# A change to a kernel

A Trainium2 kernel in raw Bass for eight cores. Each change is traced through the code before it is run; then its result is given, and at the end why.

## The reference

~~~python
import math
import jax, jax.numpy as jnp
from jax import lax
import numpy as np
D_MODEL = 2048
BATCH = 4
SEQ = 2048
DEPTH = 1
D_MIX = D_MODEL
ATTN_WIDTH = D_MIX // 2
GMLP_WIDTH = D_MIX - ATTN_WIDTH
ATTN_HEAD_DIM = 128
N_ATTN_HEADS = ATTN_WIDTH // ATTN_HEAD_DIM
DIFF_HALF = ATTN_HEAD_DIM // 2
ROPE_DIM = DIFF_HALF // 4
ROPE_THETA = 500000.0
N_GMLP_HEADS = 8
GMLP_HEAD_DIM = GMLP_WIDTH // N_GMLP_HEADS
CHUNK = 128
Q_BLOCK = 128
QK_WIDTH = N_ATTN_HEADS * 2 * DIFF_HALF
IN_WIDTH = 2 * QK_WIDTH + ATTN_WIDTH + 2 * GMLP_WIDTH
D_FF = 5632
CONV_WIDTH = 3
PLE_DIM = 256
EPS = 1e-6
kernel_name = "hybrid_diffattn_gmlp_convffn_encoder"
def rms_norm(x, g):
    xf = x.astype(jnp.float32)
    y = xf * lax.rsqrt(jnp.mean(xf * xf, axis=-1, keepdims=True) + EPS)
    return (y * g.astype(jnp.float32)).astype(x.dtype)
def layer_norm(x, g, b):
    xf = x.astype(jnp.float32)
    mu = jnp.mean(xf, axis=-1, keepdims=True)
    var = jnp.mean(jnp.square(xf - mu), axis=-1, keepdims=True)
    y = (xf - mu) * lax.rsqrt(var + EPS)
    return (y * g.astype(jnp.float32) + b.astype(jnp.float32)).astype(x.dtype)
def rope_tables(positions, dtype):
    inv_freq = ROPE_THETA ** (-jnp.arange(0, ROPE_DIM, 2, dtype=jnp.float32) / ROPE_DIM)
    ang = positions.astype(jnp.float32)[..., None] * inv_freq
    cos = jnp.cos(ang)[:, :, None, None, :].astype(dtype)
    sin = jnp.sin(ang)[:, :, None, None, :].astype(dtype)
    return cos, sin
def apply_partial_rope(t, cos, sin):
    half = ROPE_DIM // 2
    r1 = t[..., :half]
    r2 = t[..., half:ROPE_DIM]
    rotated = jnp.concatenate([r1 * cos - r2 * sin, r2 * cos + r1 * sin], axis=-1)
    return jnp.concatenate([rotated, t[..., ROPE_DIM:]], axis=-1)
def diff_attention(q, k, v, lam, lambda_init, g_subln):
    B, S = q.shape[0], q.shape[1]
    nb = S // Q_BLOCK
    scale = DIFF_HALF ** -0.5
    qb = q.reshape(B, nb, Q_BLOCK, N_ATTN_HEADS, 2, DIFF_HALF).transpose(1, 0, 2, 3, 4, 5)
    def block(qi):
        s = jnp.einsum('bqhcd,bkhcd->bhcqk', qi, k).astype(jnp.float32) * scale
        pr = jax.nn.softmax(s, axis=-1)
        a = pr[:, :, 0] - lam * pr[:, :, 1]
        return jnp.einsum('bhqk,bkhd->bqhd', a.astype(v.dtype), v)
    o = lax.map(block, qb)
    o = o.transpose(1, 0, 2, 3, 4).reshape(B, S, N_ATTN_HEADS, ATTN_HEAD_DIM)
    o = rms_norm(o, g_subln) * (1.0 - lambda_init)
    return o.reshape(B, S, ATTN_WIDTH)
def spatial_gating(u, v, ln_g, ln_b, w_s, b_s):
    B, S = u.shape[0], u.shape[1]
    u = jax.nn.gelu(u, approximate=False)
    v = layer_norm(jax.nn.gelu(v, approximate=False), ln_g, ln_b)
    vc = v.reshape(B, S // CHUNK, CHUNK, N_GMLP_HEADS, GMLP_HEAD_DIM)
    mixed = jnp.einsum('hpq,bcqhd->bcphd', w_s, vc) + b_s.T[None, None, :, :, None]
    return u * mixed.reshape(B, S, GMLP_WIDTH)
def conv_glu_ffn(x, w_up, conv_w, conv_b, w_down):
    h = x @ w_up
    hp = jnp.pad(h, ((0, 0), (1, 1), (0, 0)))
    h = hp[:, :-2] * conv_w[0] + hp[:, 1:-1] * conv_w[1] + hp[:, 2:] * conv_w[2] + conv_b
    g, u = jnp.split(h, 2, axis=-1)
    return (jax.nn.silu(g) * u) @ w_down
def setup_inputs(seed: int = 0) -> dict:
    key = jax.random.key(seed)
    ks = jax.random.split(key, 24)
    f32 = jnp.float32
    nrm = lambda k, shape, s: jax.random.normal(k, shape, f32) * s
    gain = lambda k, shape: 1.0 + 0.05 * jax.random.normal(k, shape, f32)
    L = DEPTH
    x = jax.random.normal(ks[0], (BATCH, SEQ, D_MODEL), f32)
    p = jax.random.normal(ks[1], (DEPTH, BATCH, SEQ, PLE_DIM), f32)
    positions = jnp.broadcast_to(jnp.arange(SEQ, dtype=jnp.int32), (BATCH, SEQ))
    return {
        "x": x,
        "p": p,
        "positions": positions,
        "g_mix": gain(ks[2], (L, D_MODEL)),
        "w_in": nrm(ks[3], (L, D_MODEL, IN_WIDTH), D_MODEL ** -0.5),
        "lambda_q1": nrm(ks[4], (L, DIFF_HALF), 0.1),
        "lambda_k1": nrm(ks[5], (L, DIFF_HALF), 0.1),
        "lambda_q2": nrm(ks[6], (L, DIFF_HALF), 0.1),
        "lambda_k2": nrm(ks[7], (L, DIFF_HALF), 0.1),
        "g_subln": gain(ks[8], (L, ATTN_HEAD_DIM)),
        "gmlp_ln_g": gain(ks[9], (L, GMLP_WIDTH)),
        "gmlp_ln_b": nrm(ks[10], (L, GMLP_WIDTH), 0.02),
        "w_spatial": nrm(ks[11], (L, N_GMLP_HEADS, CHUNK, CHUNK), CHUNK ** -0.5),
        "b_spatial": gain(ks[12], (L, N_GMLP_HEADS, CHUNK)),
        "w_out": nrm(ks[13], (L, D_MIX, D_MODEL), D_MIX ** -0.5),
        "g_ffn": gain(ks[14], (L, D_MODEL)),
        "w_up": nrm(ks[15], (L, D_MODEL, 2 * D_FF), D_MODEL ** -0.5),
        "conv_w": nrm(ks[16], (L, CONV_WIDTH, 2 * D_FF), CONV_WIDTH ** -0.5),
        "conv_b": nrm(ks[17], (L, 2 * D_FF), 0.02),
        "w_down": nrm(ks[18], (L, D_FF, D_MODEL), D_FF ** -0.5),
        "g_ple": gain(ks[19], (L, D_MODEL)),
        "w_ple_gate": nrm(ks[20], (L, D_MODEL, D_MODEL), D_MODEL ** -0.5),
        "w_ple_up": nrm(ks[21], (L, PLE_DIM, D_MODEL), PLE_DIM ** -0.5),
        "g_final": gain(ks[22], (D_MODEL,)),
    }
def reference(x, p, positions, g_mix, w_in, lambda_q1, lambda_k1, lambda_q2, lambda_k2,
              g_subln, gmlp_ln_g, gmlp_ln_b, w_spatial, b_spatial, w_out, g_ffn,
              w_up, conv_w, conv_b, w_down, g_ple, w_ple_gate, w_ple_up, g_final):
    B, S = x.shape[0], x.shape[1]
    cos, sin = rope_tables(positions, x.dtype)
    h = x
    for i in range(DEPTH):
        a = rms_norm(h, g_mix[i])
        z = a @ w_in[i]
        o0, o1, o2, o3 = QK_WIDTH, 2 * QK_WIDTH, 2 * QK_WIDTH + ATTN_WIDTH, 2 * QK_WIDTH + ATTN_WIDTH + GMLP_WIDTH
        q = z[..., :o0].reshape(B, S, N_ATTN_HEADS, 2, DIFF_HALF)
        k = z[..., o0:o1].reshape(B, S, N_ATTN_HEADS, 2, DIFF_HALF)
        v = z[..., o1:o2].reshape(B, S, N_ATTN_HEADS, ATTN_HEAD_DIM)
        gu = z[..., o2:o3]
        gv = z[..., o3:]
        q = apply_partial_rope(q, cos, sin)
        k = apply_partial_rope(k, cos, sin)
        lambda_init = 0.8 - 0.6 * math.exp(-0.3 * i)
        lam = (jnp.exp(jnp.sum(lambda_q1[i].astype(jnp.float32) * lambda_k1[i].astype(jnp.float32)))
               - jnp.exp(jnp.sum(lambda_q2[i].astype(jnp.float32) * lambda_k2[i].astype(jnp.float32)))
               + lambda_init)
        attn_out = diff_attention(q, k, v, lam, lambda_init, g_subln[i])
        gmlp_out = spatial_gating(gu, gv, gmlp_ln_g[i], gmlp_ln_b[i],
                                  w_spatial[i], b_spatial[i])
        mix = jnp.concatenate([attn_out, gmlp_out], axis=-1)
        h = h + mix @ w_out[i]
        h = h + conv_glu_ffn(rms_norm(h, g_ffn[i]), w_up[i], conv_w[i], conv_b[i], w_down[i])
        gate = jax.nn.sigmoid(rms_norm(h, g_ple[i]) @ w_ple_gate[i])
        h = h + (p[i] @ w_ple_up[i]) * gate
    return rms_norm(h, g_final)
~~~

## The kernel

This version passes the check below. Parts that the changes do not touch are left out, as marked.

~~~python
import itertools
import math
import types
from contextlib import ExitStack
import numpy as np
import concourse.bass as bass
import concourse.mybir as mybir
from concourse.bass_utils import run_bass_kernel_spmd
F32 = mybir.dt.float32
BF16 = mybir.dt.bfloat16
I32 = mybir.dt.int32
AF = mybir.ActivationFunctionType
# ... lines 13 to 15 left out
S = 2048
NOWN = 1024
DFF = 5632
EPS = 1e-6
# ... lines 20 to 31 left out
class Reg:
    __slots__ = ("w", "r", "name")
    def __init__(self, name=""):
        self.w = None
        self.r = {}
        self.name = name
class DSem:
    def __init__(self, sem):
        self.sem = sem
        self.cnt = 0
class Eng:
    def __init__(self, name):
        self.name = name
        self.items = []
        self.sem = None
        self.cnt = 0
# ... lines 48 to 50 left out
class Plan:
    def __init__(self, sems):
        self.pool = list(sems)
# ... lines 54 to 57 left out
    def new_dsem(self):
        d = DSem(self.newsem())
        self.dsems.append(d)
        return d
    def _waits(self, e, reads, writes):
        deps = {}
        def add(tok):
            if tok is None:
                return
            sem, val = tok
            k = id(sem)
            if k in deps:
                if deps[k][1] < val:
                    deps[k] = (sem, val)
            else:
                deps[k] = (sem, val)
# ... lines 74 to 80 left out
        for k, (sem, val) in deps.items():
# ... lines 82 to 86 left out
            waits.append((sem, val))
# ... lines 88 to 97 left out
    def op(self, en, fn, reads=(), writes=(), inc=True):
        e = self.E[en]
        if e.sem is None or (e.cnt >= EPOCH and not e.pending):
            e.sem = self.newsem()
            e.owned.add(id(e.sem))
            e.cnt = 0
        waits = self._waits(e, reads, writes)
        tok = (e.sem, e.cnt + 1)
        e.items.append((waits, _freeze(fn), ("inc", e.sem) if inc else None))
        if inc:
            e.cnt += 1
            e.pending = False
        else:
            e.pending = True
        self._mark(tok, reads, writes)
    def dma(self, en, fn, dsem, reads=(), writes=(), after=()):
        e = self.E[en]
        waits = self._waits(e, reads, list(writes) + list(after))
        dsem.cnt += 16
        tok = (dsem.sem, dsem.cnt)
        e.items.append((waits, _freeze(fn), ("dma", dsem.sem)))
        self._mark(tok, reads, writes)
    def inherit(self, new, olds):
        for o in olds:
            for tok in ([o.w] if o.w else []) + list(o.r.values()):
                k = id(tok[0])
                if k not in new.r or new.r[k][1] < tok[1]:
                    new.r[k] = tok
    def barrier(self, engines=("pe", "act", "dve", "pool", "sp")):
        toks = []
        for n, e in self.E.items():
            assert not e.pending
            if e.sem is not None and e.cnt > 0:
                toks.append((e.sem, e.cnt))
        for d in self.dsems:
            if d.cnt > 0:
                toks.append((d.sem, d.cnt))
        for n in engines:
            e = self.E[n]
            waits = []
            for sem, val in toks:
                k = id(sem)
# ... lines 140 to 144 left out
                waits.append((sem, val))
            if waits:
                e.items.append((waits, None, None))
    def replay(self, en, eng):
        for waits, fn, post in self.E[en].items:
            for sem, val in waits:
                eng.wait_ge(sem, val)
# ... lines 152 to 157 left out
NB = 342
BLK = ((0, 342), (342, 342), (684, 342))
NT = 1026
def build_nc():
    nc = bass.Bass("TRN2", target_bir_lowering=False, dynamic_dma_scratch_size=4096)
    def din(name, shape, dt=F32):
        return nc.dram_tensor(name, list(shape), dt, kind="ExternalInput").ap()
    xo_d = din("xo", [2, 8, 128, 1024])
    xa_d = din("xa", [2, 8, 128, 1024])
    xh_d = din("xh", [2, 128, 1024])
# ... lines 168 to 182 left out
    wo_d = din("wo", [16, 128, 2048])
# ... lines 184 to 187 left out
    y_d = nc.dram_tensor("y", [16, 128, NOWN], F32, kind="ExternalOutput").ap()
    TOTAL = 225000 // 4
    with ExitStack() as es:
        big = es.enter_context(nc.sbuf_tensor("big", [128, TOTAL], F32))
        ps = es.enter_context(nc.psum_tensor("ps", [128, 8, 512], F32))
        sems = [es.enter_context(nc.semaphore("s%d" % i)) for i in range(100)]
        P = Plan(sems)
        off = [0]
        def carve(nbytes):
            o = off[0]
            off[0] += (nbytes + 31) // 32 * 32
            assert off[0] <= TOTAL * 4, off[0]
            return o
        def V(o, dt, *dims):
            n = 1
            for d_ in dims:
                n *= d_
            assert o % 4 == 0
            if dt == F32 or dt == I32:
                ap = big[:, o // 4:o // 4 + n]
                if dt == I32:
                    ap = ap.bitcast(I32)
            else:
                ap = big[:, o // 4:o // 4 + (n + 1) // 2].bitcast(BF16)
                if n % 2:
                    ap = ap[:, 0:n]
            if len(dims) == 2:
                ap = ap.rearrange("p (a b) -> p a b", a=dims[0])
            elif len(dims) == 3:
                ap = ap.rearrange("p (a b c) -> p a b c", a=dims[0], b=dims[1])
            return ap
        Z1 = carve(36864)
        Z2 = carve(32768)
        Z3 = carve(32768)
        Z5 = carve(32768)
        Z4 = carve(16640)
        Z6 = carve(16640)
        NW = 6
        ZW = carve(NW * 4096)
        ZT = carve(2 * 4128)
        ZR = carve(4128)
        ZRO = carve(4128)
# ... lines 230 to 235 stand in the diff
        lams = V(carve(32), F32, 8)
        neglam = lams[:, 4:5]
        wsTb = V(carve(2048), BF16, 8, 128)
        cw = V(carve(1408), F32, 88, 4)
        rtok = V(carve(96), F32, 24)
        stat = V(carve(512), F32, 128)
        ZQ = carve(1376)
        invf = V(carve(32), F32, 8)[:, 0:1]
        xga = V(Z1, BF16, 16, 1152)
        xgb = V(Z2, BF16, 16, 1024)
        kT = V(Z3, BF16, 8, 2048)
# ... lines 247 to 254 left out
        TC = V(ZT, F32, 1032)
        TS = V(ZT + 4128, F32, 1032)
        rown = V(ZR, F32, 1032)
        roth = V(ZRO, F32, 1024)
        KS = [V(ZS + i * 2080, BF16, 1040) for i in range(3)]
        KB = [V(ZS + i * 1040, BF16, 512) for i in range(6)]
        RT = [V(Z6 + 8256 + i * 2048, F32, 512) for i in range(4)]
        TO = [V(Z4 + i * 4096, F32, 1024) for i in range(2)]
        posi = V(Z4 + 8192, I32, NT)
        ang = V(Z4 + 12304, F32, NT)
        angk = V(Z6, F32, NT)
        angi = V(Z6 + 4128, I32, NT)
        gel = V(Z2, BF16, 9, 1024)
        biash = V(Z2 + 18432, F32, 8, 128)
        ut = [V(Z2 + 22528 + i * 4128, F32, 1032) for i in range(2)]
# ... lines 270 to 284 stand in the diff
        hg = V(Z5 - 64, BF16, 16, NT)
        ACT_O = [Z3 + i * 2048 for i in range(15)] + [Z4 + i * 2048 for i in range(16)]
        hf = [V(ZT + i * 4128, F32, 1032) for i in range(2)]
        ta = [V(ZR, F32, 1024), V(ZS, F32, 1024)]
        sgb = [V(ZS + 4096, BF16, 1024), V(ZE, BF16, 1024)]
        rffn = V(ZRO, F32, 1032)
        Rb = [Reg("bank%d" % i) for i in range(8)]
        R_c = Reg("const")
# ... lines 293 to 299 left out
        def pe(out, lhsT, rhs, start, stop, reads, writes, inc):
            P.op("pe", lambda e: e.matmul(out, lhsT=lhsT, rhs=rhs, start=start, stop=stop), reads=reads, writes=writes, inc=inc)
        def act(out, in_, func, reads, writes, **kw):
            P.op("act", lambda e: e.activation(out=out, in_=in_, func=func, **kw), reads=reads, writes=writes)
        def tt(out, a, b, op, reads, writes, en="dve"):
            P.op(en, lambda e: e.tensor_tensor(out=out, in0=a, in1=b, op=op), reads=reads, writes=writes)
        def stt(out, a, sc, b, op0, op1, reads, writes):
            P.op("dve", lambda e: e.scalar_tensor_tensor(out=out, in0=a, scalar=sc, in1=b, op0=op0, op1=op1), reads=reads, writes=writes)
        def tsc(out, a, s1, s2, op0, op1, reads, writes, en="dve"):
            if s2 is None:
                P.op(en, lambda e: e.tensor_scalar(out=out, in0=a, scalar1=s1, scalar2=None, op0=op0), reads=reads, writes=writes)
            else:
                P.op(en, lambda e: e.tensor_scalar(out=out, in0=a, scalar1=s1, scalar2=s2, op0=op0, op1=op1), reads=reads, writes=writes)
        def cpy(out, a, reads, writes, en="dve"):
            P.op(en, lambda e: e.tensor_copy(out=out, in_=a), reads=reads, writes=writes)
        WU = []
        def four(w, a, b):
            return [w[a, u] for u in range(4)] if b is None else [w[t] for t in range(a, b)]
# ... lines 318 to 325 stand in the diff
            gr.append((a0_, n_))
            a0_ += n_
        ffn_order = []
        for gi, (p0, npr) in enumerate(gr):
            ffn_order += [("up", gi, p) for p in range(p0 + (1 if gi else 0), p0 + npr)]
            if gi + 1 < len(gr):
                ffn_order.append(("up", gi + 1, gr[gi + 1][0]))
            ffn_order.append(("down", gi, 0))
        for kind, gi, p in ffn_order:
            if kind == "up":
                WU += [wup_d[p], wup_d[44 + p]]
            else:
# ... lines 338 to 343 stand in the diff
                self.once = once
                self.reg = Reg("w")
                self.ds = P.new_dsem()
        wfree = [Slot(ZW + i * 4096) for i in range(NW)]
        wlive = []
        wnext = [0]
        wuse = [0]
        def pump(limit=1000, reads=()):
            while wfree and wnext[0] < min(limit, len(WU)):
                sl = wfree.pop(0)
                src = WU[wnext[0]]
                wnext[0] += 1
                dst = V(sl.o, BF16, 2048) if len(src.shape) == 2 else V(sl.o, BF16, src.shape[1], 128)
                P.dma("pool", lambda e: e.dma_start(out=dst, in_=src), sl.ds, reads=reads, writes=[sl.reg])
                wlive.append(sl)
        def take(n=1):
            got = wlive[wuse[0]:wuse[0] + n]
            assert len(got) == n
            wuse[0] += n
# ... lines 363 to 373 stand in the diff
            P.dma(en, lambda e: e.dma_start(out=dst, in_=src), P.new_dsem(), writes=[cr[nm]], after=after)
        cload("gcols", gcols, gcols_d)
        DS_x = [P.new_dsem() for _ in range(4)]
        x_i = [0]
        sq_i = [0]
        R_XS = [Reg() for _ in range(4)]
        R_SQ = [Reg() for _ in range(2)]
        R_ACC = [Reg(), Reg()]
        R_xgb = [[Reg() for _ in range(16)] for _ in range(2)]
        R_xga = [[Reg() for _ in range(16)] for _ in range(3)]
        x_q = []
        def x_issue(src):
# ... lines 386 to 388 left out
            P.dma("sp", lambda e: e.dma_start(out=XS[s], in_=src), DS_x[s], writes=[R_XS[s]])
            x_q.append(s)
        def load_piece(c0, dst, R_dst, a, i):
# ... lines 392 to 395 left out
            tsc(dst[:, k1, c0:c0 + 512], xs[:, 1, :], gcols[:, 0, k1:k1 + 1], None, ALU.mult, None, [R_XS[s], cr["gcols"]],
# ... lines 397 to 399 left out
            else:
# ... lines 401 to 403 left out
                tt(ACC[a], ACC[a], SQ[q], ALU.add, [R_SQ[q]], [R_ACC[a]])
            if i == 7:
                tt(ACC[a][:, 0:512], ACC[a][:, 0:512], ACC[a][:, 512:1024], ALU.add, [], [R_ACC[a]])
        def load_halo(a, i):
# ... lines 408 to 415 left out
            P.op("dve", lambda e: e.tensor_reduce(out=dst, in_=SQ[q].rearrange("p (k n) -> p n k", k=8), axis=AX.X, op=ALU.add),
                 reads=[R_SQ[q]], writes=[R_ACC[a]])
            if i == 1:
                tt(ACC[a][:, 0:128], ACC[a][:, 0:128], ACC[a][:, 128:256], ALU.add, [], [R_ACC[a]])
                for k in range(1, 16):
                    R_xga[2][k] = R_xga[2][0]
        def lnexp(dst, R_dst):
            act(dst, dst, AF.Ln, [], [R_dst])
            act(dst, dst, AF.Exp, [], [R_dst], scale=-0.5)
        def rstd_bcast(acc, R_acc, n, dst, R_dst, b, scale=1.0 / D):
            pe(ps[:, b, 0:n], onesf, acc, True, True, [R_acc, R_c], [Rb[b]], True)
# ... lines 427 to 444 left out
        def table_steps(which, n, tabs, rstd, R_r, R_t):
# ... lines 446 to 449 left out
            P.dma("sp", lambda e: e.dma_start(out=pi, in_=pos_d[which]), P.new_dsem(), writes=[cr["pos"]])
# ... lines 451 to 476 left out
        R_KS = [Reg() for _ in range(3)]
        DS_k = [P.new_dsem() for _ in range(3)]
# ... lines 479 to 482 left out
        def move(st, R_st, ds, pieces, n, dstT, R_list, col, after):
            rg = Reg()
            for d0, hh, s0, m in pieces:
                P.dma("sp", lambda e: e.dma_start(out=dstT[d0:d0 + m, hh, col:col + n], in_=st[s0:s0 + m, 0:n]), ds,
                      reads=[R_st], after=after)
                R_list[hh].append(rg)
            rg.w = (ds.sem, ds.cnt)
# ... lines 490 to 529 left out
        R_tca = [Reg()]
        R_kT = [[[] for _ in range(8)] for _ in range(2)]
# ... lines 532 to 534 left out
        DS_kb = [P.new_dsem() for _ in range(6)]
# ... lines 536 to 548 left out
        def k_mm(t, blk, b):
# ... lines 550 to 552 left out
            wt = V(kslots[t].o, BF16, 16, 128)
# ... lines 554 to 651 left out
        for _ in steps:
# ... lines 653 to 665 left out
        P.dma("sp", lambda e: e.dma_start(out=biash, in_=bsb_d), P.new_dsem(), writes=[R_bias])
        for r in R_KS:
            P.inherit(r, R_KB)
        TB = [(0, 1, 2), (3, 4, 5)]
# ... lines 670 to 693 left out
        TB = [(0, 1, 2), (3, 4, 5)]
        def b3(ap, m=NB):
            return ap[:, 0:3 * m].rearrange("p (a b) -> p a b", a=3)
        def gu_tile(t):
            (sl,) = take()
            wt = V(sl.o, BF16, 16, 128)
            bs = TB[t % 2]
# ... lines 701 to 736 left out
        def spatial_mm():
# ... lines 738 to 745 left out
            stt(sx.rearrange("p (a b) -> p a b", a=4), ps[:, b, :].rearrange("p (a b) -> p a b", a=4), lncols[:, 0, hh:hh + 1],
                biash[:, hh, :].unsqueeze(1).broadcast_to([128, 4, 128]), ALU.mult, ALU.add, [Rb[b], R_bias, cr["lncols"]], [R_sx])
# ... lines 748 to 752 left out
        def q_mm(t):
            (sl0[t],) = take()
            wt = V(sl0[t].o, BF16, 16, 128)
            bs = TB[t % 2]
            for bi, (x0, m) in enumerate(BLK):
                for kc in range(16):
                    pe(ps[:, bs[bi], 0:m], wt[:, kc, :], xga[:, kc, x0:x0 + m], kc == 0, kc == 15, [sl0[t].reg] + xra(x0, m, kc),
                       [Rb[bs[bi]]], kc == 15)
# ... lines 761 to 764 left out
        pa, ra = ps[:, 0:3, 0:NB], [Rb[0], Rb[1], Rb[2]]
        pb, rb = ps[:, 3:6, 0:NB], [Rb[3], Rb[4], Rb[5]]
        tt(b3(ut[0]), pa, b3(TC), ALU.mult, ra + R_tca, [R_ut[0]])
        tt(b3(ut[1]), pa, b3(TS), ALU.mult, ra + R_tca, [R_ut[1]])
        for bi, (x0, m) in enumerate(BLK):
            for which, (tab, base, s, op) in enumerate(((TS, 0, s1, ALU.subtract), (TC, 1, s2, ALU.add))):
                tmp, R_tmp = RQ[2 + which], R_RQ[2 + which]
                tt(tmp, ps[:, 3 + bi, 0:NB], tab[:, x0:x0 + m], ALU.mult, [Rb[3 + bi]] + R_tca, [R_tmp])
                if which == 0:
                    tt(KS[s][:, x0:x0 + m], ut[0][:, x0:x0 + m], tmp, ALU.subtract, [R_ut[0], R_tmp], [R_KS[s]])
                else:
                    tt(KS[s][:, x0:x0 + m], tmp, ut[1][:, x0:x0 + m], ALU.add, [R_ut[1], R_tmp], [R_KS[s]])
        move(KS[s1], R_KS[s1], DS_k[s1], rope_pieces(0), NT, qT, R_qm, 0, oldx)
        move(KS[s2], R_KS[s2], DS_k[s2], rope_pieces(1), NT, qT, R_qm, 0, oldx)
        for t in range(2, 8):
            q_mm(t)
            s = kslot()
            bs = TB[t % 2]
            tt(b3(KS[s]), ps[:, bs[0]:bs[0] + 3, 0:NB], b3(rown), ALU.mult, [Rb[i] for i in bs] + R_rown, [R_KS[s]])
            move(KS[s], R_KS[s], DS_k[s], rest_pieces(t - 2), NT, qT, R_qm, 0, oldx)
# ... lines 785 to 787 left out
        def spatial_halo():
            for hh in range(8):
                pe(ps[:, 7, 2 * hh:2 * hh + 2], gel[:, 8, hh * 128:(hh + 1) * 128], wsTb[:, hh, 0:2], True, True, [R_gel[8], cr["wsT"]], [Rb[7]],
                   hh == 7)
            hx = ut[0][:, 0:16].rearrange("p (a b) -> p a b", a=8)
            tt(hx, ps[:, 7, 0:16].rearrange("p (a b) -> p a b", a=8), lncols[:, 0, :].unsqueeze(2).broadcast_to([128, 8, 2]), ALU.mult,
               [Rb[7], cr["lncols"]], [R_ut[0]])
            tt(hx, hx, biash[:, :, 0:2], ALU.add, [R_bias], [R_ut[0]])
            tt(mixG[:, :, 1024:1026], mixG[:, :, 1024:1026], hx, ALU.mult, [R_ut[0]], R_u)
# ... lines 797 to 803 stand in the diff
            P.dma("sp", lambda e: e.dma_start(out=h[:, 2 * i:2 * i + 2, 512:684], in_=src_h[1][i][:, :, 0:172]), DS_h[i], after=oldh)
            for j in (2 * i, 2 * i + 1):
                for b in range(2):
                    R_h[j][b].w = (DS_h[i].sem, DS_h[i].cnt)
        def h_last(i, gate, after=()):
            P.dma("sp", lambda e: e.dma_start(out=h[:, 2 * i:2 * i + 2, 684:1024], in_=src_h[1][i][:, :, 172:512]), DS_h[i],
# ... lines 810 to 838 stand in the diff
        units = [(b, hh) for b in range(3) for hh in range(8)]
        LAG = 2
        for i in range(2):
            P.op("dve", lambda e: e.memset(qz[i], 0.0), writes=[R_qz[i]])
        def q_pad(u):
            b, hh = units[u]
            for c in range(2):
                cpy(qz[u % 2][64 * c:64 * c + 64, c, :], qT[64 * c:64 * c + 64, hh, b * NB:(b + 1) * NB], R_qm[hh] + [R_qb[hh][b]],
                    [R_qz[u % 2]])
        q_pad(0)
        def emit_qk(k):
            u, kt = k // 16, k % 16
            b, hh = units[u]
            s = k % 2
# ... lines 853 to 859 stand in the diff
            (b, hh), kt = units[k // 16], k % 16
            p = k % NP
# ... lines 862 to 895 stand in the diff
            tt(OO, XO[:, 0, :], LA[:, 0, :], ALU.mult, [R_XO, R_la], [R_oo])
# ... lines 897 to 906 stand in the diff
            else:
                act(RM, RM, AF.Exp, [], [R_rm], scale=-0.5)
        def post_out(u):
            b, hh = units[u]
            stt(mixA[:, hh, b * NB:(b + 1) * NB], OO, gsubc, RM, ALU.mult, ALU.mult, [R_oo, R_rm, R_lam], [R_qb[hh][b]])
        later_sq = []
        def flush_sq(n=100):
# ... lines 914 to 916 left out
        def add_sq(b, j, hd):
            ha = hacc[:, b * NB:(b + 1) * NB]
            if j == 0:
                act(ha, hd, AF.Square, [R_h[j][b]], [R_hacc[b]])
            else:
                act(hsq, hd, AF.Square, [R_h[j][b]], [R_hsq])
                tt(ha, ha, hsq, ALU.add, [R_hsq], [R_hacc[b]])
        def wout_gen(b, ob, late=None):
            for j in range(16):
                (sl,) = take()
                wt = V(sl.o, BF16, 16, 128)
                bk = ob[j % len(ob)]
                for n_, kc in enumerate(list(range(8, 16)) + list(range(8))):
                    src = mixA if kc < 8 else mixG
                    rr = [R_qb[kc][b]] if kc < 8 else [R_u[kc - 8]]
                    pe(ps[:, bk, 0:NB], wt[:, kc, :], src[:, kc % 8, b * NB:(b + 1) * NB], n_ == 0, n_ == 15, [sl.reg] + rr, [Rb[bk]],
                       n_ == 15)
                    if n_ == 15:
                        release([sl])
                        hd = h[:, j, b * NB:(b + 1) * NB]
                        tt(hd, hd, ps[:, bk, 0:NB], ALU.add, [Rb[bk]], [R_h[j][b]])
                        if late is not None:
                            late(j, hd)
                        else:
                            later_sq.append(lambda b=b, j=j, hd=hd: add_sq(b, j, hd))
                    yield 1
        def fill(gen, n):
            for _ in range(n):
                if next(gen, None) is None:
                    break
# ... lines 947 to 967 stand in the diff
                elif not sp_done[0]:
                    spatial_halo()
                    sp_done[0] = True
# ... lines 971 to 988 stand in the diff
                if 1 <= u <= 4:
                    h_first(u - 1, gate)
# ... lines 991 to 1013 stand in the diff
        for r in R_hg:
            P.inherit(r, oldk)
        hacc2 = LA[:, 1, :]
        hq = [RM, LA[:, 0, :]]
        R_r0, R_r1 = Reg(), Reg()
        R_hq = [R_rm, R_r0]
# ... lines 1020 to 1038 stand in the diff
                rr = [R_qb[kc][2]] if kc < 8 else [R_u[kc - 8]]
                pe(ps[:, bk, 0:NB], wt[:, kc, :], src[:, kc % 8, 2 * NB:NT], n_ == 0, n_ == 15, [sl.reg] + rr, [Rb[bk]], n_ in (14, 15))
            if n1 == 16:
                release([sl])
# ... lines 1043 to 1081 stand in the diff
                pe(ps[:, bk, 0:NB], onesf, acc, True, True, [Ra, R_c], [Rb[bk]], True)
                tsc(rffn[:, b * NB:(b + 1) * NB], ps[:, bk, 0:NB], 1.0 / D, EPS, ALU.mult, ALU.add, [Rb[bk]], [R_rf])
            lnexp(rffn[:, 0:NT], R_rf)
        R_hf = [Reg(), Reg()]
        R_ta = [Reg(), Reg()]
        R_sg = [Reg(), Reg()]
        R_act = [Reg() for _ in range(31)]
        actb = [V(o, BF16, 1024) for o in ACT_O]
        for r in R_hf:
            P.inherit(r, R_P)
        P.inherit(R_ta[0], [R_rm, R_r0, R_r1])
        P.inherit(R_ta[1], [R_XO, R_oo] + R_P)
        P.inherit(R_sg[0], [R_XO, R_oo] + R_P)
        for i in range(31):
            P.inherit(R_act[i], oldk + wonce if i < 15 else [r for l in R_qb for r in l] + [r for l in R_qm for r in l] + R_u)
# ... lines 1097 to 1100 left out
        first_tile = [True]
        def up_pair(p):
            slot = p % 31
            for sel in range(2):
                (sl,) = take()
                wt = V(sl.o, BF16, 16, 128)
                blk = sel * 44 + p
                s = f_i[0] % 2
# ... lines 1109 to 1117 stand in the diff
                    ffn_rstd()
                    P.inherit(R_sg[1], R_hacc)
                tt(hf[s][:, 1:1 + NT].rearrange("p (a b) -> p a b", a=3), ps[:, bs[0]:bs[0] + 3, 0:NB], b3(rffn), ALU.mult,
                   [Rb[i] for i in bs] + [R_rf], [R_hf[s]])
                act(ta[s], hf[s][:, 1:1025], AF.Identity, [R_hf[s], cr["cw"]], [R_ta[s]], scale=cw[:, blk, 1:2], bias=cw[:, blk, 3:4])
                stt(ta[s], hf[s][:, 0:1024], cw[:, blk, 0:1], ta[s], ALU.mult, ALU.add, [R_hf[s], cr["cw"]], [R_ta[s]])
                stt(ta[s], hf[s][:, 2:1026], cw[:, blk, 2:3], ta[s], ALU.mult, ALU.add, [R_hf[s], cr["cw"]], [R_ta[s]])
                if sel == 0:
# ... lines 1126 to 1128 left out
        PB = [(6, 7), (0, 1), (2, 3), (4, 5)]
        R_xp = [Reg() for _ in range(16)]
        xp = V(Z5, BF16, 16, 1024)
        sqb = hf
        sq2 = [V(ZT, F32, 1024), V(ZT + 4128, F32, 1024)]
# ... lines 1134 to 1136 left out
        def sumsq(j):
            hd = h[:, j, 0:1024]
            if j == 0:
                act(hac3, hd, AF.Square, [R_h[j][0]], [R_ta[0]])
            else:
                act(sq2[j % 2], hd, AF.Square, [R_h[j][0]], [R_hf[j % 2]])
                tt(hac3, hac3, sq2[j % 2], ALU.add, [R_hf[j % 2]], [R_ta[0]])
        def down(gi, last):
            p0, npr = gr[gi]
            if last:
                for r in R_xp:
                    P.inherit(r, R_hg)
            for j in range(16):
                (sl,) = take()
                wt = V(sl.o, BF16, npr, 128)
                bs = PB[dn_i[0] % 4]
                dn_i[0] += 1
                for i in range(npr):
                    slot = (p0 + i) % 31
                    for bk in range(2):
                        pe(ps[:, bs[bk], :], wt[:, i, :], actb[slot][:, bk * 512:(bk + 1) * 512], i == 0, i == npr - 1,
                           [sl.reg, R_act[slot]], [Rb[bs[bk]]], i == npr - 1)
                release([sl])
                tt(h2(j), h2(j), ps[:, bs[0]:bs[0] + 2, :], ALU.add, [Rb[bs[0]], Rb[bs[1]]], [R_h[j][0], R_h[j][1], R_h[j][2]])
                if last:
                    act(xp[:, j, :], h[:, j, 0:1024], AF.Copy, [R_h[j][0], cr["gcols"]], [R_xp[j]], scale=gcols[:, 2, j:j + 1])
# ... lines 1163 to 1182 left out
        for i in range(8):
            sl = Slot(Z3 + i * 4096)
            P.inherit(sl.reg, R_act[0:15] + R_hg)
            wfree.append(sl)
        for i in range(2):
            sl = Slot(Z4 + 20480 + i * 4096)
# ... lines 1189 to 1201 left out
        for bk in range(2):
# ... lines 1203 to 1216 left out
        DS_y = [P.new_dsem() for _ in range(4)]
# ... lines 1218 to 1248 left out
        for bk in range(2):
            c0 = bk * 512
            for j in range(16):
                wt = V(wgs[j].o, BF16, 16, 128)
# ... lines 1253 to 1280 left out
        for n_, e_ in P.E.items():
            assert not e_.pending, n_
        with nc.Block() as block:
            @block.tensor
            def _(eng):
                P.replay("pe", eng)
            @block.scalar
            def _(eng):
                P.replay("act", eng)
            @block.vector
            def _(eng):
                P.replay("dve", eng)
            @block.gpsimd
            def _(eng):
                P.replay("pool", eng)
            @block.sync
            def _(eng):
                P.replay("sp", eng)
    return nc
def make_in_maps(inp):
# ... lines 1301 to 1328 left out
    bs = sq("b_spatial")
# ... lines 1330 to 1368 left out
~~~

## The check

Each version is built for the chip and then run in the instruction-level simulator with its race detector on. The run must end, and the outputs must be finite and agree with the reference within bounds. A version can fail by a data race, a semaphore race, a deadlock, NaN or inf, wrong values, a read of memory that it has not written, or a refusal by the build. The simulator fills memory that was never written with NaN and refuses most reads of bytes that still belong to an earlier tile. The race detector takes semaphore waits and drains, with what follows from them, as order. Queue order serves between TensorE's matmuls and transposes, except in the row-tile case below; on another engine it does not order a compute instruction's write after an earlier compute instruction's read, whatever the distance. It also counts as data races, when nothing orders them, two engines on one PSUM bank and 32-partition quadrant, reads included; two matmuls from different row tiles of one tiling mode into one bank and quadrant; and two Pool instructions in which different Q7 cores both read or both write the same 16 partitions, the cores being counted from each operand's start partition. A wait on an engine's compute instruction covers its earlier compute instructions. Most reads of SBUF or PSUM bytes last written under another tensor's name are refused, padding included.

## Change 1, to the kernel above

~~~diff
--- before.py
+++ after.py
@@ -230,6 +230,7 @@
         ZS = carve(3 * 2080)
         onesf = V(carve(512), F32, 128)
         onesb = V(carve(256), BF16, 128)
+        selw = [V(carve(256), BF16, 128) for _ in range(2)]
         gcols = V(carve(256), F32, 4, 16)
         lncols = V(carve(64), F32, 2, 8)
         gsubc = V(carve(32), F32, 8)[:, 0:1]
@@ -270,15 +271,16 @@
         to = Z5 + 16384
         lamv = V(to + 160, F32, 4, 64)
         lamt = V(to + 1184, F32, 2, 64)
-        Pb = [V(o, BF16, 2, NB) for o in [ZT + i * 1368 for i in range(6)] + [ZS + 4104]]
+        ZH = [Z1 + 4104 * j + 2736 for j in range(8)]
+        Pb = [V(o, BF16, 2, NB) for o in [ZT + i * 1368 for i in range(6)] + [ZS + 4104] + ZH[0:5]]
         NP = len(Pb)
         XO = V(ZS, F32, 2, NB)
         OO = V(ZS + 2736, F32, NB)
         qz = [V(o, BF16, 2, NB) for o in (ZRO + 2052, carve(1376))]
         R0, R1, RM = [V(ZR + i * 1368, F32, NB) for i in range(3)]
         LA = V(ZR, F32, 2, NB)
-        S3 = [V(ZRO + i * 684, BF16, NB) for i in range(3)]
-        RS = RM
+        S3 = [[V(ZRO + i * 684, BF16, NB) for i in range(3)], [V(o, BF16, NB) for o in (ZH[5], ZH[5] + 684, ZH[6])]]
+        RS = V(ZH[7], F32, NB)
         hsq = V(ZQ, F32, NB)
         h = V(Z1, F32, 16, NT)
         ZE = Z1 + 65664
@@ -318,8 +320,9 @@
         WU += four(wk_d, 2, 8) + four(wv_d, 0, None) + four(wk_d, 0, 2) + four(wv_d, 1, None)
         WU += four(wu_d, 0, 4) + four(wgv_d, 0, None) + four(wu_d, 4, 8) + four(wgv_d, 1, None)
         WU += [wq_d[t] for t in range(8)]
-        for _ in range(3):
+        for _ in range(2):
             WU += [wo_d[t] for t in range(16)]
+        WU += [wo_d[t] for t in list(range(8, 16)) + list(range(8))]
         gr = []
         a0_ = 0
         for n_ in GROUPS:
@@ -338,6 +341,7 @@
                 p0, npr = gr[gi]
                 WU += [wdn_d[j, :, p0:p0 + npr, :] for j in range(16)]
         WU += [wg_d[t] for t in range(16)]
+        W_LAST = 8 + 8 + 16 + 8 + 32
         class Slot:
             def __init__(self, o, once=False):
                 self.o = o
@@ -363,11 +367,15 @@
             return got
         def release(sls):
             for sl in sls:
-                if not sl.once:
+                if not (sl.once and wuse[0] > W_LAST):
                     wfree.append(sl)
             pump()
         P.op("dve", lambda e: e.memset(onesf, 1.0), writes=[R_c])
         P.op("dve", lambda e: e.memset(onesb, 1.0), writes=[R_c])
+        P.op("dve", lambda e: e.memset(selw[0], 0.0), writes=[R_c])
+        P.op("dve", lambda e: e.memset(selw[1], 0.0), writes=[R_c])
+        for g in range(4):
+            P.op("dve", lambda e: e.memset(selw[g % 2][32 * g:32 * g + 32, :], 1.0 / 32), writes=[R_c])
         cr = {}
         def cload(nm, dst, src, en="sp", after=()):
             cr[nm] = Reg(nm)
@@ -797,7 +805,7 @@
         R_h = [[Reg() for _ in range(3)] for _ in range(16)]
         oldh = R_xga[0] + R_xga[1] + R_xga[2] + oldb + R_gel + R_ut + [R_bias]
         DS_h = [P.new_dsem() for _ in range(8)]
-        DS_hh = P.new_dsem()
+        DS_hh = [P.new_dsem() for _ in range(2)]
         src_h = [[xa_d[bk, i].rearrange("p (a b) -> p a b", a=2) for i in range(8)] for bk in range(2)]
         def h_first(i, gate):
             P.dma("sp", lambda e: e.dma_start(out=h[:, 2 * i:2 * i + 2, 0:512], in_=src_h[0][i]), DS_h[i], after=gate + oldh)
@@ -810,29 +818,23 @@
                   reads=[R_h[2 * i][0]], after=gate + list(after) + oldh)
             for j in (2 * i, 2 * i + 1):
                 R_h[j][2].w = (DS_h[i].sem, DS_h[i].cnt)
-        def h_tail(after):
-            for i in range(2):
-                src = xh_d[i].rearrange("p (a b) -> p a b", a=8)[:, :, 0:2]
-                P.dma("sp", lambda e: e.dma_start(out=h[:, 8 * i:8 * i + 8, 1024:1026], in_=src), DS_hh, after=list(after) + oldh)
-            for j in range(16):
-                R_h[j][2].r = {0: (DS_hh.sem, DS_hh.cnt)}
-        SM = h[:, 0, 684:1026]
-        LB = [h[:, 1, 684:1026], h[:, 2, 684:1026]]
-        R_sm, R_la, R_lb, R_yb = Reg(), Reg(), Reg(), Reg()
-        DS_l, DS_yb = P.new_dsem(), P.new_dsem()
-        for r in (R_sm, R_lb):
-            P.inherit(r, oldh)
+        def h_tail(i, after=()):
+            src = xh_d[i].rearrange("p (a b) -> p a b", a=8)[:, :, 0:2]
+            P.dma("sp", lambda e: e.dma_start(out=h[:, 8 * i:8 * i + 8, 1024:1026], in_=src), DS_hh[i], after=list(after) + oldh)
+            for j in range(8 * i, 8 * i + 8):
+                R_h[j][2].r = {0: (DS_hh[i].sem, DS_hh[i].cnt)}
         R_P = [Reg() for _ in range(NP)]
         for r in R_P:
-            P.inherit(r, R_tca + R_KS)
+            P.inherit(r, R_tca + R_KS + oldh)
         R_XO, R_oo, R_qz = Reg(), Reg(), [Reg(), Reg()]
         for r in [R_XO, R_oo]:
             P.inherit(r, R_KS)
-        R_s3, R_rm, R_hsq = [Reg() for _ in range(3)]
-        R_rs = R_rm
+        R_s3, R_rs, R_la, R_rm, R_hsq = [Reg(), Reg()], Reg(), Reg(), Reg(), Reg()
+        P.inherit(R_rs, oldh)
+        P.inherit(R_s3[1], oldh)
         for r in (R_la, R_rm):
             P.inherit(r, R_rown)
-        for r in [R_s3] + R_qz:
+        for r in [R_s3[0]] + R_qz:
             P.inherit(r, [R_bn] + R_roth + R_RQ[2:])
         hacc = V(ZE, F32, 684)
         R_hacc = [Reg(), Reg()]
@@ -853,7 +855,7 @@
             rq = R_kT[0][hh] if kt < 8 else R_kT[1][hh]
             for c in range(2):
                 pe(ps[:, 2 * s + c, 0:NB], kT[:, hh, kt * 128:(kt + 1) * 128], qz[u % 2][:, c, :], True, True,
-                   (rq if kt in (0, 8) else []) + [R_qz[u % 2]], [Rb[2 * s + c]], c == 1)
+                   rq + [R_qz[u % 2]], [Rb[2 * s + c]], c == 1)
             p = k % NP
             act(Pb[p], ps[:, 2 * s:2 * s + 2, 0:NB], AF.Exp, [Rb[2 * s], Rb[2 * s + 1]], [R_P[p]], scale=0.125)
         def emit_av(k):
@@ -862,34 +864,27 @@
             for c in range(2):
                 pe(ps[:, 4 + c, 0:NB], Vt[:, kt, hh * 128:(hh + 1) * 128], Pb[p][:, c, :], kt == 0, kt == 15,
                    [R_P[p], R_V[kt][hh // 4]], [Rb[4 + c]], c == 1)
-            if kt % 4 == 3:
-                for w in range(8):
+            if kt % 8 == 7:
+                for w in range(16):
                     g = w % 4
-                    pp = (k - 3 + w // 2) % NP
-                    pe(ps[32 * g:32 * g + 32, 6, 0:NB], onesb[:, 0:32], Pb[pp][:, w % 2, :], kt == 3 and w < 4, kt == 15 and w >= 4,
-                       [R_P[pp], R_c], [Rb[6]], w == 7)
+                    pp = (k - 7 + w // 2) % NP
+                    pe(ps[32 * g:32 * g + 32, 6, 0:NB], onesb[:, 0:32], Pb[pp][:, w % 2, :], kt == 7 and w < 4, kt == 15 and w >= 12,
+                       [R_P[pp], R_c], [Rb[6]], w == 15)
             if kt == 15:
                 cpy(XO, ps[:, 4:6, 0:NB], [Rb[4], Rb[5]], [R_XO])
-                cpy(SM, ps[:, 6, 0:NB], [Rb[6]], [R_sm])
-                yb = y_d[0, 4 * (k // 16 % 2):4 * (k // 16 % 2) + 4, 0:NB]
-                P.dma("sp", lambda e: e.dma_start(out=yb, in_=h[0:128:32, 0, 684:1026]), DS_yb, reads=[R_sm], writes=[R_yb])
-                P.dma("sp", lambda e: e.dma_start(out=LA, in_=yb[0:2, :].partition_broadcast(128)), DS_l, reads=[R_yb], writes=[R_la])
-                P.dma("sp", lambda e: e.dma_start(out=h[:, 1:3, 684:1026], in_=yb[2:4, :].partition_broadcast(128)), DS_l, reads=[R_yb],
-                      writes=[R_lb])
-                R_la.w = R_lb.w = (DS_l.sem, DS_l.cnt)
-        def split3(src, rr):
-            cpy(S3[0], src, rr, [R_s3])
-            tt(RS, src, S3[0], ALU.subtract, rr + [R_s3], [R_rs])
-            cpy(S3[1], RS, [R_rs], [R_s3])
-            tt(S3[2], RS, S3[1], ALU.subtract, [R_rs], [R_s3])
-        def sum3(w):
-            for i in range(3):
-                pe(ps[:, 7, 0:NB], w, S3[i], i == 0, i == 2, [R_s3, R_c], [Rb[7]], i == 2)
-        def post_add(u):
-            for c in range(2):
-                tt(LA[:, c, :], LA[:, c, :], LB[c], ALU.add, [R_lb], [R_la])
-        def post_ln(u):
-            act(LA, LA, AF.Ln, [], [R_la])
+                split3(ps[:, 6, 0:NB], [Rb[6]], 0)
+        def split3(src, rr, i):
+            S, Rs = S3[i], R_s3[i]
+            cpy(S[0], src, rr, [Rs])
+            tt(RS, src, S[0], ALU.subtract, rr + [Rs], [R_rs])
+            cpy(S[1], RS, [R_rs], [Rs])
+            tt(S[2], RS, S[1], ALU.subtract, [R_rs], [Rs])
+        def sum3(w, i):
+            for n in range(3):
+                pe(ps[:, 6, 0:NB], w, S3[i][n], n == 0, n == 2, [R_s3[i], R_c], [Rb[6]], n == 2)
+        def post_ln(u, c):
+            sum3(selw[c], 0)
+            act(LA[:, c, :], ps[:, 6, 0:NB], AF.Ln, [Rb[6]], [R_la])
         def post_exp(u):
             act(LA, LA, AF.Exp, [], [R_la], scale=-1.0)
         def post_o(u):
@@ -897,10 +892,10 @@
             stt(LA[:, 1, :], XO[:, 1, :], neglam, LA[:, 1, :], ALU.mult, ALU.mult, [R_XO, R_lam], [R_la])
             tt(OO, OO, LA[:, 1, :], ALU.add, [R_la], [R_oo])
             tt(RM, OO, OO, ALU.mult, [R_oo], [R_rm])
-            split3(RM, [R_rm])
+            split3(RM, [R_rm], 1)
         def post_b(u):
-            sum3(onesb)
-            tsc(RM, ps[:, 7, 0:NB], 1.0 / 128, EPS, ALU.mult, ALU.add, [Rb[7]], [R_rm])
+            sum3(onesb, 1)
+            tsc(RM, ps[:, 6, 0:NB], 1.0 / 128, EPS, ALU.mult, ALU.add, [Rb[6]], [R_rm])
         def post_rs(u, i):
             if i == 0:
                 act(RM, RM, AF.Ln, [], [R_rm])
@@ -947,21 +942,22 @@
         sp_done = [False]
         wonce = []
         gen = itertools.chain(wout_gen(0, [7]), wout_gen(1, [7]))
-        FILL = [0, 0, 3, 2, 2, 2, 2, 2, 3, 2, 2, 2, 2, 3, 3, 2]
+        FILL = [1, 1, 1, 1, 2, 1, 1, 1, 1, 1, 1, 2, 1, 1, 0, 0]
         nstep = 16 * 24
         for k in range(nstep + LAG):
             u, st = k // 16, k % 16
-            if u == 23 and st == 0:
-                for i in range(7):
-                    sl = Slot(Z3 + i * 4096, True)
-                    P.inherit(sl.reg, R_kT[0][i] + R_kT[1][i])
-                    wfree.append(sl)
-                    wonce.append(sl.reg)
+            if 17 <= u < 24 and st == 0:
+                i = u - 17
+                sl = Slot(Z3 + i * 4096, True)
+                P.inherit(sl.reg, R_kT[0][i] + R_kT[1][i])
+                wfree.append(sl)
+                wonce.append(sl.reg)
                 pump()
             if k < nstep:
                 emit_qk(k)
-            nf = FILL[st] if 9 <= u < 24 else 0
-            fill(gen, nf - nf // 2)
+            fl = 9 <= u < 24
+            if fl:
+                fill(gen, FILL[2 * st % 16])
             if u < 9 and st in (3, 8, 12):
                 if sp_i[0] < 16:
                     spatial_mm()
@@ -971,18 +967,17 @@
                     for r in R_hacc:
                         P.inherit(r, R_ut)
             ka = k - LAG
-            if u >= 2 and st == 1:
-                post_b(u - 2)
             if ka >= 0 and ka % 16 != 0:
                 if ka % 16 == 1:
                     emit_av(ka - 1)
                 emit_av(ka)
-            fill(gen, nf // 2)
+            if fl:
+                fill(gen, FILL[2 * st % 16 + 1])
             if u >= 24:
                 continue
             if u < 23 and st == 9:
                 q_pad(u + 1)
-            if st in (12, 14):
+            if st in (2, 12):
                 flush_sq(1)
             gate = [R_P[k % NP]]
             if st == 6:
@@ -991,23 +986,27 @@
                 elif 7 <= u <= 8:
                     h_first(2 * u - 10, gate)
                     h_first(2 * u - 9, gate)
-                elif 10 <= u < 16:
-                    h_last(u - 8, gate)
+                elif 10 <= u < 14:
+                    h_last(u - 6, gate)
+                    if u == 13:
+                        h_tail(1)
             if u >= 1:
-                if st == 8:
-                    post_add(u - 1)
+                if st == 5:
+                    post_ln(u - 1, 0)
+                if st == 7:
+                    post_ln(u - 1, 1)
                 if st == 10:
-                    post_ln(u - 1)
-                if st == 11:
                     post_exp(u - 1)
                 if st == 11:
                     post_o(u - 1)
             if u >= 2:
                 if st == 3:
+                    post_b(u - 2)
+                if st == 6:
                     post_rs(u - 2, 0)
-                if st == 4:
+                if st == 8:
                     post_rs(u - 2, 1)
-                if st == 5:
+                if st == 9:
                     post_out(u - 2)
         oldk = [r for l in (R_kT[0] + R_kT[1]) for r in l] + [r for l in R_V for r in l]
         R_hg = [Reg() for _ in range(16)]
@@ -1020,19 +1019,20 @@
         def hg_copy(j):
             act(hg[:, j, 0:2 * NB], h[:, j, 0:2 * NB], AF.Copy, [R_h[j][0], R_h[j][1], cr["gcols"]], [R_hg[j]], scale=gcols[:, 1, j:j + 1])
         def late(j, hd):
-            if j == 0:
+            if j == OJ[0]:
                 act(hacc2, hd, AF.Square, [R_h[j][2]], [R_r1])
             else:
                 act(hq[j % 2], hd, AF.Square, [R_h[j][2]], [R_hq[j % 2]])
                 tt(hacc2, hacc2, hq[j % 2], ALU.add, [R_hq[j % 2]], [R_r1])
             act(hg[:, j, 2 * NB:NT], hd, AF.Copy, [R_h[j][2], cr["gcols"]], [R_hg[j]], scale=gcols[:, 1, j:j + 1])
         lsl = {}
-        def wl(j, n0, n1):
+        def wl(m, n0, n1):
+            j = OJ[m]
             if n0 == 0:
-                (lsl[j],) = take()
-            sl = lsl[j]
+                (lsl[m],) = take()
+            sl = lsl[m]
             wt = V(sl.o, BF16, 16, 128)
-            bk = j % 6
+            bk = m % 6
             for n_ in range(n0, n1):
                 kc = (n_ + 8) % 16
                 src = mixA if kc < 8 else mixG
@@ -1043,39 +1043,46 @@
                 hd = h[:, j, 2 * NB:NT]
                 tt(hd, hd, ps[:, bk, 0:NB], ALU.add, [Rb[bk]], [R_h[j][2]])
                 late(j, hd)
+        OJ = list(range(8, 16)) + list(range(8))
+        fill(gen, 10)
+        post_b(22)
         post_rs(22, 0)
         post_rs(22, 1)
         post_out(22)
+        fill(gen, 8)
+        post_ln(23, 0)
+        fill(gen, 8)
+        post_ln(23, 1)
         fill(gen, 1000)
-        post_add(23)
         for i in range(2):
-            h_last(i, [], [R_sm, R_lb])
-        h_tail([R_sm, R_lb])
-        post_ln(23)
+            h_last(i, [], R_P)
         post_exp(23)
         post_o(23)
         flush_sq()
-        for j in range(8):
+        for j in OJ[:6]:
             hg_copy(j)
-        for j in range(4):
-            wl(j, 0, 15)
+        for n in range(4):
+            wl(n, 0, 15)
         post_b(23)
+        for i in range(2, 4):
+            h_last(i, [], R_P + [R_rs, R_s3[1]])
+        h_tail(0, R_P + [R_rs, R_s3[1]])
         post_rs(23, 0)
         post_rs(23, 1)
         post_out(23)
         for r in (R_r0, R_r1):
             P.inherit(r, [R_la])
-        for j in range(8, 16):
+        for j in OJ[6:]:
             hg_copy(j)
-        for j in range(4, 6):
-            wl(j, 0, 15)
-        for j in range(6):
-            wl(j, 15, 16)
-        for j in range(6, 16):
-            wl(j, 0, 16)
+        for n in range(4, 6):
+            wl(n, 0, 15)
+        for n in range(6):
+            wl(n, 15, 16)
+        for n in range(6, 16):
+            wl(n, 0, 16)
         R_rf = Reg("rffn")
         def ffn_rstd():
-            P.inherit(R_rf, [R_s3] + R_qz)
+            P.inherit(R_rf, [R_s3[0]] + R_qz)
             for b in range(3):
                 acc, Ra = (hacc[:, b * NB:(b + 1) * NB], R_hacc[b]) if b < 2 else (hacc2, R_r1)
                 bk = 6 + b % 2
@@ -1109,9 +1116,9 @@
                 f_i[0] += 1
                 bs = TB[s]
                 for bi, (x0, m) in enumerate(BLK):
-                    for kc in range(16):
-                        pe(ps[:, bs[bi], 0:m], wt[:, kc, :], hg[:, kc, x0:x0 + m], kc == 0, kc == 15, [sl.reg, R_hg[kc]], [Rb[bs[bi]]],
-                           kc == 15)
+                    for n_, kc in enumerate(OJ):
+                        pe(ps[:, bs[bi], 0:m], wt[:, kc, :], hg[:, kc, x0:x0 + m], n_ == 0, n_ == 15, [sl.reg, R_hg[kc]], [Rb[bs[bi]]],
+                           n_ == 15)
                 release([sl])
                 if first_tile[0]:
                     first_tile[0] = False
~~~

### Trace

1. Hunks in order.
   - Adds `selw`, two [128,128] BF16.
   - Adds `ZH`, eight 1368-byte pieces, extending `Pb` from 7 to 12. `S3` becomes two sets, and `RS` moves to `ZH[7]`.
   - Third `wo_d` round is reordered to 8..15, 0..7.
   - `W_LAST` and the `release` rule.
   - Memsets of `selw`.
   - `DS_hh` split in two, `h_tail(i)`; `SM`, `LB`, the DRAM round trip and their semaphores go.
   - `emit_qk` reads `rq` on every trip.
   - Row sums every 8 tiles in bank 6; `split3` and `sum3` take an index, on bank 6 instead of 7.
   - `post_ln(u, c)` through `selw`.
   - `FILL` and its indexing, kT slots freed from u=17, new step numbers for `post_*`, `flush_sq`, `h_last`, `h_tail`.
   - Tail reordered with `OJ`; the FFN contraction is reordered too.

2. Space. Z1..Z6 take 36864+3*32768+2*16640 = 168448. ZW brings 193024, ZT 201280, ZR and ZRO 209536, ZS 215776. onesf, onesb and selw bring 217056; gcols, lncols and gsubc 217408; lams 217440; wsTb 219488; cw 220896; rtok and stat 221504; ZQ 222880; invf 222912; the `qz` carve 224288. The limit is 225000, so the printed carves fit with 712 bytes over. Any carve in left-out lines is unseen.

3. `selw`. Group g holds the sum for c = w%2 = g%2, because w%4 = g. `selw[g % 2][32g:32g+32]` is 1/32, and two groups of 32 identical rows feed each c: 2*32*(S_g)/32 gives both partial sums added. Correct. The writes are on `R_c`, which `sum3` reads.

4. `ZH` against `h`. An `h` row is 4104 bytes and column 684 is at 2736, so `ZH[j]` is exactly `h[:, j, 684:1026]` for j 0..7. Can an h load land there early? In the loop `h_last(u - 6)` runs for u=10..13, i = 4..7, rows 8..15; `h_tail(1)` is rows 8..15 too. Rows 0..3 are loaded after `R_P`, rows 4..7 after `R_P + [R_rs, R_s3[1]]`, planned behind `post_b(23)`. `oldh` is inherited by R_P, R_rs and R_s3[1]. No overlap remains.

5. Probability ring. At `emit_av(k)` with kt=7 the sums read k-7..k, while `emit_qk` has reached k+2, overwriting k-10 (12 slots). R_P orders it anyway.

6. Bank 6. Unit u's row sums start at kt=7, which is st 9 (LAG 2), and end at kt=15, st 1 of the next unit, where `split3(...,0)` reads them. Then `post_b` at st 3 and `post_ln` at st 5 and 7 use the bank, all before st 9. No accumulation is open in between. The start flag at w<4 reaches each quadrant once. The Trainium skill's PSUM page says first_mm clears bits per bank and quadrant, which suits these four groups. Rb[6] orders the engines.

7. `XO` is written at st 1 and read at st 11. `RM` for u-2 is finished at st 9 and rewritten at st 11 by `post_o(u-1)`. `S3[1]` is written at st 11 and read at st 3 of the next unit. `LA` is filled at 5 and 7, exponentiated at 10. All in order.

8. Weight slots. Entries before wo: 16+16+8 = 40; `W_LAST` = 72 is the end of the second wo round. Slot i is freed at u=17+i, when unit 16+i (head i, block 2) has planned all its QK; R_kT now carries every read, so the inherit is complete. With 13 slots, prefetch at wuse=72 reaches index 84, below 88, so every once slot is consumed by `wl` before `R_act` inherits `wonce`. `OJ` matches the WU order.

9. `FILL`. The sum is 16, used twice a unit: 32 steps, the former total. But does each read of `mixA` come after its `post_out`? `wout_gen` yields after each matmul, contraction order 8..15 then 0..7, so the 16th step reads `mixA[:, 7, ...]` with `R_qb[7][b]`. At u=9 the running counts are: st 0: 2; st 1: 4; st 2: 7; st 3: 9; st 4: 11; st 5: 14; st 6: 16. So the kc=7 matmul of output tile j=0, block 0, is emitted at u=9, st 6.

10. When is `mixA[:, 7, 0:342]` written? Unit 7 is (b=0, hh=7). `post_out(u - 2)` for u=9 now stands under `st == 9`. That is three trips after the read. Before the change it stood at st 5, while the old `FILL` had given only 3+2+2+2 = 9 steps by then, so kc=7 came later. The dependency record is built in plan order: the matmul sees R_qb[7][0] with no token from `post_out(7)`, and `post_out(7)` then waits for the matmul as for an earlier reader. Ordered, but in the wrong direction.

11. Are the other heads safe? kc=6 is unit 6, `post_out(6)` at u=8. Tile j=1 reads kc=7 on step 32, at u=9 st 14, after the write. So only j=0 is hit in block 0. For block 1, the generator has done 8*32 = 256 steps at the end of u=16, so tile j=0 again reads head 7 at u=17, st 6, with `post_out(15)` at st 9. Same fault.

12. What do the bytes hold? `mixA` is defined in left-out lines. `post_out` marks R_qb, which `q_pad` also reads for qT, and the act slots over Z4 and Z6 inherit only R_qb, R_qm and R_u; this points to mixA lying over qT. Then the matmul takes rotated q of head 7: written, finite, already loaded. No NaN or race follows. Output features 0..127 over 684 tokens get q·w in place of attention·w: with q near unit size, an error of roughly sqrt(128)/sqrt(2048) = 0.25 against h near 1, carried through the FFN.

13. Remaining places. After the loop 480 of 512 steps are done; 10+8+8+rest completes them. `post_b(22)` follows `split3` of unit 23 through Rb[6]. `late` starts its accumulator at `OJ[0]`. `h_tail` sets R_h[j][2].r beside the w from `h_last`, so the add waits for both. Nothing closes badly.

14. Weighing. The one fault is certain on every schedule: head 7 of blocks 0 and 1 is consumed for output tile 0 before it is produced. Since the plan orders the write after the read, the detector should have nothing to report, and the forecast is finite but wrong output. The uncertainty is the check's bound and the unseen definition of `mixA`.

Verdict before the run: it gives wrong values (chance of passing: 6 in 100).

### Result

The version gave wrong values.

~~~text
output 0 (4, 2048, 2048): relative error 5.144e-02 (under 2e-2 is asked for); farthest at (3, 1783, 114): -1.4099256992340088 for -0.27956312894821167
~~~

## Trying a fix

Steps 9 to 11 found it: tile `j` = 0 reads head 7 before `post_out`. The message's relative error 5.144e-02 is finite, and its farthest feature, 114, lies in that tile. A repair must plan `post_out(u - 2)` before st 6; retiming it keeps `FILL` unchanged.

~~~diff
--- before.py
+++ after.py
@@ -1003,9 +1003,9 @@
                 if st == 3:
                     post_b(u - 2)
-                if st == 6:
+                if st == 4:
                     post_rs(u - 2, 0)
-                if st == 8:
+                if st == 5:
                     post_rs(u - 2, 1)
-                if st == 9:
+                if st == 5:
                     post_out(u - 2)
         oldk = [r for l in (R_kT[0] + R_kT[1]) for r in l] + [r for l in R_V for r in l]
~~~

By st 5 only 14 steps have been emitted, so the 16th, at st 6, follows `post_out` at u=9 and u=17. `post_b` at st 3 still precedes `post_rs`; `RM` and `OO` are not rewritten until st 11, and `post_ln` writes `LA`, not `RM`. No space or semaphore is added. The remaining risk is a smaller second value error hidden by the first; the observed size fits the one tile well. Chance of passing: 93 in 100.

The patched version passed the check.

The pass confirms that planning `post_out` at st 5 cures the fault; the patched version was not run on a chip. "A repair must plan `post_out(u - 2)` before st 6" is too strong: starting the fill some trips later in unit 9, so that its 16th step falls after st 9, would mend both blocks too. The patch gives up the change's wider spacing of `post_rs` and `post_out` behind `post_b`.

## Why change 1 failed

The deciding rule is in the code: `op` calls `_waits` and then `_mark` as each instruction is planned, so the waits follow plan order (the body of `_mark` is left out). The starting kernel had `post_out` at st 5, after 9 fill steps, which protected head 7. A chip would be harmed too (not run), since the semaphores enforce the wrong order.

The trace in hindsight. Steps 9 to 11 decided it, and they hold. Step 12 rested on left-out lines for what the stale bytes hold ("this points to mixA lying over qT"); the finite result agrees that they had been written but does not prove they were q. Its estimate of 0.25 on 128 of 2048 features and 684 of 1024 columns gives about 0.05 overall, near the reported error. The printed lines do not place the message's token 1783 in a block, since the body of `make_in_maps`, which lays tokens on columns, is left out; only feature 114 ties the message to output tile 0. The open doubt about the check's bound is settled: under 2e-2 was asked for. The space in unseen lines, left open in step 2, also closes, since the version built and ran. Step 13's finding that nothing else closes badly agrees with the pass of the patched version.

To carry over. When a change reschedules filler work and moves a producer to another step, count the filler's items by trip and compare the first read of the last-produced operand with its write, for every block. Trackers that derive waits from plan order turn a late-planned producer into a silent stale read where the bytes were already written under the same tensor's name.
